# A change to a kernel

A Trainium2 kernel in raw Bass. Each change is traced through the code before it is run; then its result is given, and at the end why.

## The inputs

From the reference program:

~~~python
D_MODEL = 1024
BATCH = 1
SEQ = 1024
DEPTH = 1
MIX_WIDTH = D_MODEL
ATT_WIDTH = MIX_WIDTH // 2
RNN_WIDTH = MIX_WIDTH - ATT_WIDTH
N_ATT_HEADS = 4
ATT_HEAD_DIM = ATT_WIDTH // N_ATT_HEADS
QK_DIM = ATT_HEAD_DIM // 2
N_RNN_BLOCKS = 8
RNN_BLOCK = RNN_WIDTH // N_RNN_BLOCKS
CONV_WIDTH = 4
LRU_C = 8.0
N_GROUPS = 4
EXPERTS_PER_GROUP = 8
N_EXPERTS = N_GROUPS * EXPERTS_PER_GROUP
TOP_K = 2
EXPERT_FF = D_MODEL // 2
Q_BLOCK = 128
MOE_CHUNK = 128
NORM_EPS = 1e-6
HEAD_NORM_EPS = 1e-5
IN_COLS = 3 * ATT_WIDTH + 2 * RNN_WIDTH
kernel_name = 'hymba_diffattn_rglru_hiermoe'
_drawn_inputs = setup_inputs
def setup_inputs(seed: int = 0) -> dict:
    key = jax.random.key(seed)
    ks = jax.random.split(key, 24)
    f32 = jnp.float32
    nrm = lambda k, shape, scale: jax.random.normal(k, shape, f32) * scale
    u = jax.random.uniform(ks[12], (DEPTH, RNN_WIDTH), f32, 0.9, 0.999)
    sa = u ** (1.0 / LRU_C)
    return {
        'x': jax.random.normal(ks[0], (BATCH, SEQ, D_MODEL), f32),
        'mix_norm_w': 1.0 + nrm(ks[1], (DEPTH, D_MODEL), 0.02),
        'w_in': nrm(ks[2], (DEPTH, D_MODEL, IN_COLS), D_MODEL ** -0.5),
        'lambda_q1': nrm(ks[3], (DEPTH, QK_DIM), 0.1),
        'lambda_k1': nrm(ks[4], (DEPTH, QK_DIM), 0.1),
        'lambda_q2': nrm(ks[5], (DEPTH, QK_DIM), 0.1),
        'lambda_k2': nrm(ks[6], (DEPTH, QK_DIM), 0.1),
        'head_norm_w': 1.0 + nrm(ks[7], (DEPTH, ATT_HEAD_DIM), 0.02),
        'conv_w': nrm(ks[8], (DEPTH, CONV_WIDTH, RNN_WIDTH), CONV_WIDTH ** -0.5),
        'conv_b': nrm(ks[9], (DEPTH, RNN_WIDTH), 0.01),
        'w_rgate': nrm(ks[10], (DEPTH, N_RNN_BLOCKS, RNN_BLOCK, RNN_BLOCK), RNN_BLOCK ** -0.5),
        'b_rgate': nrm(ks[11], (DEPTH, RNN_WIDTH), 0.01),
        'w_igate': nrm(ks[13], (DEPTH, N_RNN_BLOCKS, RNN_BLOCK, RNN_BLOCK), RNN_BLOCK ** -0.5),
        'b_igate': nrm(ks[14], (DEPTH, RNN_WIDTH), 0.01),
        'lru_lambda': jnp.log(sa) - jnp.log1p(-sa),
        'w_out': nrm(ks[15], (DEPTH, MIX_WIDTH, D_MODEL), MIX_WIDTH ** -0.5),
        'ffn_norm_w': 1.0 + nrm(ks[16], (DEPTH, D_MODEL), 0.02),
        'w_router_group': nrm(ks[17], (DEPTH, D_MODEL, N_GROUPS), D_MODEL ** -0.5),
        'b_router_group': nrm(ks[18], (DEPTH, N_GROUPS), 0.01),
        'w_router_expert': nrm(ks[19], (DEPTH, D_MODEL, N_EXPERTS), D_MODEL ** -0.5),
        'b_router_expert': nrm(ks[20], (DEPTH, N_EXPERTS), 0.01),
        'w_exp_gate': nrm(ks[21], (DEPTH, N_EXPERTS, D_MODEL, EXPERT_FF), D_MODEL ** -0.5),
        'w_exp_up': nrm(ks[22], (DEPTH, N_EXPERTS, D_MODEL, EXPERT_FF), D_MODEL ** -0.5),
        'w_exp_down': nrm(ks[23], (DEPTH, N_EXPERTS, EXPERT_FF, D_MODEL), EXPERT_FF ** -0.5),
        'final_norm_w': 1.0 + nrm(jax.random.fold_in(key, 99), (D_MODEL,), 0.02),
    }
def setup_inputs(seed=0):
    import zlib
    import numpy as np
    out = dict(_drawn_inputs(seed))
    spreads = {}
    factors = {'lambda_q2': 35.024,
     'b_rgate': 35.199,
     'b_igate': 33.283,
     'b_router_group': 3.235,
     'b_router_expert': 4.45,
     'final_norm_w': 8.156}
    for name, (base, spread) in spreads.items():
        noise = np.random.default_rng([zlib.crc32(name.encode()), seed]).standard_normal(out[name].shape)
        drawn = base * np.exp(spread * noise) if base else spread * noise
        out[name] = __import__('jax').numpy.asarray(drawn.astype(out[name].dtype))
    for name, factor in factors.items():
        out[name] = (out[name] * factor).astype(out[name].dtype)
    return out
~~~

## The kernel

This version passes the check below. Parts that the changes do not touch are left out, as marked.

~~~python
from contextlib import ExitStack
import concourse.bass as bass
from concourse import mybir
P = 128
F32 = mybir.dt.float32
F32R = mybir.dt.float32r
I32 = mybir.dt.int32
U32 = mybir.dt.uint32
ALU = mybir.AluOpType
ACT = mybir.ActivationFunctionType
AX = mybir.AxisListType
SEQ = 1024
D = 1024
KT = D // P
TT = SEQ // P
HALF = 512
HEADS = 4
DH = 128
QK = 64
CT = 4
# ... lines 21 to 23 left out
NG = 4
EPG = 8
NE = NG * EPG
# ... lines 27 to 29 left out
CHUNKS = NE + NX
BIG = 1e30
class Link:
    def __init__(self, eng, sem):
        self.eng, self.sem, self.n, self.i, self.per, self.mark = eng, sem, 0, None, 0, 0
    def loop(self, i, per):
        self.i, self.per, self.mark = i, per, self.n
    def again(self, i):
        assert self.n - self.mark == self.per, (self.n - self.mark, self.per)
        self.n, self.i = self.mark, i
    def end(self, times):
        assert self.n - self.mark == self.per, (self.n - self.mark, self.per)
        self.n, self.i = self.mark + self.per * times, None
# ... lines 43 to 46 left out
def span(start, n):
    return slice(start, start + n) if isinstance(start, int) else bass.ds(start, n)
def split_products(pe, out, lh, ll, rh, rl, start, stop):
# ... lines 50 to 54 left out
    for o, h in zip(out, range(len(out))):
        last = nc_mm(o, ll, rh[h], start=False, stop=stop)
    return last
def project_and_recur(nc, io, persist):
    mixT, qkvT, ident = persist["mixT"], persist["qkvT"], persist["ident"]
    with ExitStack() as ctx:
        sb = lambda name, shape, dt=F32: ctx.enter_context(nc.sbuf_tensor(name, shape, dt))
# ... lines 62 to 75 left out
        ps = [ctx.enter_context(nc.psum_tensor(f"ps_proj{n}", [P, 2, HALF], F32)) for n in range(2)]
        ps_t = [ctx.enter_context(nc.psum_tensor(f"ps_turn{n}", [P, 2, HALF], F32)) for n in range(2)]
# ... lines 78 to 93 left out
        turned = sem("turned")
# ... lines 95 to 155 left out
        def _(act):
# ... lines 157 to 160 left out
            def square(i, c):
                act.wait_ge(x_in[c], i * 16 + 16)
                act.wait_ge(turned, i * 2 + (c + 1))
                link(act.activation(xn_sb[c][:, :], x_sb[c][:, :], ACT.Square,
                                    accum_out=stat[:, 0, bass.ds(i * 2 + c, 1)]))
                act.activation(stat[:, 1, bass.ds(i * 2 + c, 1)], stat[:, 0, bass.ds(i * 2 + c, 1)], ACT.Sqrt,
                               bias=eps[:, 0:1], scale=1.0 / D).then_inc(root_ready, 1)
# ... lines 168 to 187 left out
            def gates(i, c):
# ... lines 189 to 191 left out
                link(act.activation(r_sb[:, :], ps_t[0][:, :, :].rearrange("p a n -> p (a n)"), ACT.Sigmoid,
                                    bias=chan[:, bass.ds(t + 20, 1)]))
                act.activation(i_sb[:, :], ps_t[1][:, :, :].rearrange("p a n -> p (a n)"), ACT.Sigmoid,
                               bias=chan[:, bass.ds(t + 24, 1)]).then_inc(gates_read, 1)
                act.activation(t_sb[:, :], r_sb[:, :], ACT.Tanh, scale=soft[:, 6, bass.ds(t, 1)]).then_inc(tanh_ready, 1)
                act.activation(a_sb[:, :], r_sb[:, :], ACT.Exp, scale=soft[:, 7, bass.ds(t, 1)]).then_inc(tanh_ready, 1)
                act.wait_ge(ratio_ready, t + 1)
                act.activation(t_sb[:, :], t_sb[:, :], ACT.Sqrt).then_inc(sqrt_ready, 1)
                act.activation(mixT[:, bass.ds(t, 1)], mixT[:, bass.ds(t, 1)], ACT.Gelu_apprx_tanh).then_inc(gelu_ready, 1)
# ... lines 201 to 224 left out
        def _(dve):
            link = Link(dve, dve_own)
            dve.sem_inc(x_free, 2)
            dve.sem_inc(w_free, 2)
            dve.sem_inc(lru_done, 1)
# ... lines 230 to 232 left out
            lam = chan[:, 28:32]
# ... lines 234 to 245 left out
            link(dve.scalar_tensor_tensor(out=soft[:, 5, :], in0=soft[:, 5, :], scalar=1.0, in1=soft[:, 3, :],
                                          op0=ALU.add, op1=ALU.mult))
            link(dve.scalar_tensor_tensor(out=soft[:, 5, :], in0=soft[:, 5, :], scalar=2.0, in1=soft[:, 0, :],
                                          op0=ALU.mult, op1=ALU.add))
            link(dve.tensor_scalar(soft[:, 6, :], soft[:, 5, :], 8.0, None, ALU.mult))
            dve.tensor_scalar(soft[:, 7, :], soft[:, 5, :], -8.0, None, ALU.mult).then_inc(soft_ready, 1)
            def scale(i, c):
                dve.wait_ge(root_ready, i * 2 + (c + 1))
                link(dve.reciprocal(stat[:, 2, bass.ds(i * 2 + c, 1)], stat[:, 1, bass.ds(i * 2 + c, 1)]))
# ... lines 255 to 257 left out
                dve.sem_inc(x_free, 1)
                dve.sem_inc(xn_ready, 1)
            def low(i, c):
                dve.wait_ge(hi_out, i * 2 + (c + 1))
                at = bass.ds(i * 2 * P + c * P, P)
                dve.tensor_tensor(hT_lo[:, :, at], ps_t[c][:, :, :].rearrange("p a (k n) -> p (a k) n", n=P),
                                  hT_hi[:, :, at].bitcast(F32), ALU.subtract).then_inc(lo_out, 1)
            dve.wait_ge(norm_w_in, 16)
            with dve.Fori(0, TT // 2) as i:
                link.loop(i, 4)
                scale(i, 0)
                scale(i, 1)
                low(i, 0)
                low(i, 1)
            link.end(TT // 2)
            def split_low(n, c):
                dve.wait_ge(w_hi_ready, n)
                ins = dve.tensor_tensor(w_lo[:, c % 2], w_raw[:, c // 2, :, (c % 2) * P:(c % 2 + 1) * P],
                                        w_hi[:, c % 2].bitcast(F32), ALU.subtract)
                ins.then_inc(w_lo_ready, 1)
                if c % 2 == 1:
                    dve.wait_ge(w_lo_ready, n)
                    dve.sem_inc(w_free, 1)
            def convolve(t):
                x_t = mixT[:, bass.ds(t + 4, 1)].rearrange("p o n -> p (o n)")
                link(dve.tensor_scalar(conv_x[:, :], x_t, chan[:, bass.ds(t + 12, 1)], chan[:, bass.ds(t + 16, 1)],
                                       ALU.mult, ALU.add))
                for back in (1, 2, 3):
                    link(dve.scalar_tensor_tensor(
                        out=conv_x[:, back:], in0=mixT[:, bass.ds(t + 4, 1), 0:SEQ - back].rearrange("p o n -> p (o n)"),
                        scalar=chan[:, bass.ds(t + 4 * (3 - back), 1)],
                        in1=conv_x[:, back:], op0=ALU.mult, op1=ALU.add))
                dve.sem_inc(conv_ready, 1)
            def recur(t):
                dve.wait_ge(tanh_ready, t * 2 + 2)
                link(dve.tensor_tensor(r_sb[:, :], a_sb[:, :], a_sb[:, :], ALU.mult))
                dve.scalar_tensor_tensor(out=t_sb[:, :], in0=r_sb[:, :], scalar=1.0, in1=t_sb[:, :],
                                         op0=ALU.add, op1=ALU.mult).then_inc(ratio_ready, 1)
# ... lines 296 to 298 left out
                link(dve.tensor_tensor_scan(r_sb[:, :], a_sb[:, :], i_sb[:, :], 0.0, ALU.mult, ALU.add))
                dve.wait_ge(gelu_ready, t + 1)
                gate = mixT[:, bass.ds(t, 1)].rearrange("p o n -> p (o n)")
                dve.tensor_tensor(gate, gate, r_sb[:, :], ALU.mult).then_inc(lru_done, 1)
            split_low(1, 0)
            with dve.Fori(0, 2) as i:
                for c in range(4):
                    split_low(i * 4 + (c + 2), (c + 1) % 4)
            with dve.Fori(0, 2) as i:
                link.loop(i, 2 * 8)
# ... lines 309 to 316 left out
            link.end(2)
# ... lines 318 to 320 left out
        def _(pe):
            for free, n in ((turned, 2), (lo_out, 2), (proj_done, 2), (proj_out, 2), (gates_done, 1), (gates_read, 1)):
                pe.sem_inc(free, n)
            pe.wait_ge(rows_in, 80)
            pe.wait_ge(consts, 1)
            pe.transpose(ps[0][:, 0, 0:32], rows[:, :], ident[0:32, 0:32]).then_inc(chan_t, 1)
            def turn(i, c):
                pe.wait_ge(xn_ready, i * 2 + (c + 1))
                pe.wait_ge(lo_out, i * 2 + (c + 1))
                for k in range(KT):
                    last = pe.transpose(ps_t[c][:, k // 4, (k % 4) * P:(k % 4 + 1) * P],
                                        xn_sb[c][:, k * P:(k + 1) * P], ident[:, :])
                last.then_inc(turned, 1)
            with pe.Fori(0, TT // 2) as i:
# ... lines 335 to 337 left out
            def tile(n, c):
                pe.wait_ge(w_lo_ready, n)
                pe.wait_ge(proj_out, n)
                for k in range(KT):
                    last = split_products(pe, [ps[c % 2][:, h, :] for h in range(2)],
# ... lines 343 to 346 left out
                last.then_inc(proj_done, 1)
            def gates(t):
# ... lines 349 to 351 left out
                for g in range(2):
                    for h in range(2):
                        last = pe.matmul(ps_t[g][:, h, :], gate_cur[:, g, :], conv_x[:, h * HALF:(h + 1) * HALF],
                                         start=True, stop=True)
                last.then_inc(gates_done, 1)
            with pe.Fori(0, 2) as i:
                for c in range(4):
                    tile(i * 4 + (c + 1), c)
            with pe.Fori(0, 2) as i:
                for c in range(4):
                    tile(i * 4 + (c + 9), c)
                    if c % 2 == 0:
                        gates(i * 2 + c // 2)
            for c in range(4):
                tile(17 + c, c)
def attend(nc, io, persist):
    mixT, qkvT, ident, head_ss = (persist[n] for n in ("mixT", "qkvT", "ident", "head_ss"))
    with ExitStack() as ctx:
        sb = lambda name, shape, dt=F32: ctx.enter_context(nc.sbuf_tensor(name, shape, dt))
        sem = lambda name: ctx.enter_context(nc.semaphore(name))
        q_parts = sb("q_parts", [P, 2, SEQ], F32R)
        k_parts = sb("k_parts", [P, 2, SEQ], F32R)
# ... lines 374 to 382 stand in the diff
        lam = sb("lam", [P, 8])
        row_max = sb("row_max", [P, TT, 2])
        neg_max = sb("neg_max", [P, TT, 2])
        row_sum = sb("row_sum", [P, TT, 2])
        inv_sum = sb("inv_sum", [P, TT, 2])
        coef = sb("coef", [P, TT])
        ps_s = [ctx.enter_context(nc.psum_tensor(f"ps_s{c}", [P, SEQ], F32)) for c in range(2)]
        ps_t = ctx.enter_context(nc.psum_tensor("ps_t", [P, SEQ], F32))
        ps_o = [ctx.enter_context(nc.psum_tensor(f"ps_o{n}", [P, HALF], F32)) for n in range(2)]
        lam_loaded = sem("lam_loaded")
        lam_sums = sem("lam_sums")
        lam_exp = sem("lam_exp")
        pool_own = sem("pool_own")
        bias_ready = sem("bias_ready")
        v_ready = sem("v_ready")
        qk_high = sem("qk_high")
        qk_split = sem("qk_split")
        qk_in = [sem(f"qk_in{n}") for n in range(3)]
        scores_done = sem("scores_done")
        scores_read = sem("scores_read")
        max_ready = sem("max_ready")
        exp_done = sem("exp_done")
        att_ready = sem("att_ready")
        turned = sem("turned")
        turned_out = sem("turned_out")
        pv_done = sem("pv_done")
        out_scaled = sem("out_scaled")
        out_squared = sem("out_squared")
        dve_own = sem("dve_own2")
        dve_seen = sem("dve_seen")
        block = ctx.enter_context(nc.Block("attend"))
        loads = [(0, TT // 2, slice(HALF, SEQ), True, True), (1, TT - 1, slice(P, HALF), False, True),
                 (1, TT, slice(0, P), False, True), (2, TT, slice(0, HALF), True, False)]
# ... lines 416 to 425 stand in the diff
        def _(sp):
            for n, name in enumerate(("lambda_q1", "lambda_k1", "lambda_q2", "lambda_k2")):
                sp.dma_start(lam_in[:, n, :], io[name][0].partition_broadcast(P)).then_inc(lam_loaded, 16)
            def arrange(n, cols, want_q, want_k):
                for c in range(2):
                    src = slice(QK * c, QK * c + QK)
                    for row in range(2):
                        dst = slice(QK * row, QK * row + QK)
                        if want_k:
                            sp.dma_start(kk[dst, :, c, cols].bitcast(F32), k_parts[src, :, cols].bitcast(F32)
                                         ).then_inc(qk_in[n], 16)
                        if want_q:
                            sp.dma_start(qq[dst, c, cols].bitcast(F32), q_parts[src, row, cols].bitcast(F32)
                                         ).then_inc(qk_in[n], 16)
            sp.wait_ge(qk_split, 2)
            arrange(0, slice(0, SEQ), True, True)
            with sp.Fori(1, HEADS) as h:
                sp.wait_ge(qk_split, h * 2 + 2)
                for n, used, cols, want_q, want_k in loads:
                    sp.wait_ge(scores_done, h * TT + (used - TT))
                    arrange(n, cols, want_q, want_k)
        @block.gpsimd
        def _(pool):
            pool.iota(bias8[:, :], [[8, SEQ]], base=-8 * (SEQ - P), channel_multiplier=-8,
                      allow_small_or_imprecise_dtypes=True).then_inc(pool_own, 1)
            pool.wait_ge(pool_own, 1)
            pool.affine_select(out=bias8[:, :], in_=bias8[:, :], compare_op=ALU.is_ge, fill=-BIG,
                               base=SEQ - P, pattern=[[-1, SEQ]], channel_multiplier=1).then_inc(pool_own, 1)
            pool.wait_ge(pool_own, 2)
            with pool.Fori(0, HEADS) as h:
                pool.wait_ge(scores_read, h * TT + 1)
                pool.sem_inc(pool_own, 1)
                pool.tensor_scalar(bias8[:, :], bias8[:, :], 2.0 ** (-8.0 / HEADS), 1.0,
                                   ALU.mult, ALU.mult).then_inc(bias_ready, 1)
                pool.tensor_copy(vT[:, :], tile(qkvT, h + 8)).then_inc(v_ready, 1)
        @block.scalar
        def _(act):
            act.wait_ge(lam_sums, 2)
            act.activation(lam[:, 2:4], lam[:, 0:2], ACT.Exp).then_inc(lam_exp, 1)
# ... lines 465 to 499 stand in the diff
            dve.sem_inc(scores_read, 1)
            dve.wait_ge(lam_loaded, 64)
            for n in range(2):
                dve.tensor_tensor_reduce(lam_in[:, 2 * n, :], lam_in[:, 2 * n, :], lam_in[:, 2 * n + 1, :], 1.0, 0.0,
                                         ALU.mult, ALU.add, lam[:, n:n + 1]).then_inc(lam_sums, 1)
            dve.wait_ge(lam_exp, 1)
            link(dve.tensor_tensor(lam[:, 4:5], lam[:, 3:4], lam[:, 2:3], ALU.subtract))
            link(dve.tensor_scalar(lam[:, 5:6], lam[:, 4:5], -LAM_INIT, None, ALU.add))
            def split(h):
# ... lines 509 to 554 stand in the diff
                pe.sem_inc(free, n)
            for n in range(1, 3):
                pe.sem_inc(qk_in[n], 16 * dmas[n])
            def scores(h, s):
                if s == 0:
                    for n in range(2):
                        pe.wait_ge(qk_in[n], h * (16 * dmas[n]) + 16 * dmas[n])
                if s == TT // 2:
                    pe.wait_ge(qk_in[2], h * (16 * dmas[2]) + 16 * dmas[2])
                pe.wait_ge(scores_read, h * TT + (s + 1))
                qt = slice(tile_of[s] * P, tile_of[s] * P + P)
                for c in range(2):
                    for part in range(2):
                        for lo in range(0, width[s], HALF):
                            cols = slice(lo, min(lo + HALF, width[s]))
# ... lines 570 to 601 stand in the diff
def tile_steps(eng, emit, link=None, per=0):
    for b in (-1, 0, 1):
        emit(0, b)
    with eng.Fori(0, 2) as i:
        if link:
            link.loop(i, per)
        emit(i, 2)
        emit(i, 3)
    if link:
        link.end(2)
    for b in (6, 7, 8, 9):
        emit(0, b)
def need(eng, sem, value):
    if not isinstance(value, int) or value > 0:
        eng.wait_ge(sem, value)
def mix_out(nc, io, persist):
    mixT, ident, head_ss, logits = (persist[n] for n in ("mixT", "ident", "head_ss", "logits"))
    with ExitStack() as ctx:
        sb = lambda name, shape, dt=F32: ctx.enter_context(nc.sbuf_tensor(name, shape, dt))
# ... lines 621 to 626 left out
        heads_n = sb("heads_n", [P, 2, HEADS * DH])
# ... lines 628 to 632 left out
        head_w = sb("head_w", [P, DH])
        head_r = sb("head_r", [P, HEADS * TT])
# ... lines 635 to 638 left out
        ps_c = [ctx.enter_context(nc.psum_tensor(f"ps_c{n}", [P, HALF], F32)) for n in range(2)]
        ps_y = [ctx.enter_context(nc.psum_tensor(f"ps_y{n}", [P, D], F32)) for n in range(2)]
        ps_h = ctx.enter_context(nc.psum_tensor("ps_h", [P, D], F32))
# ... lines 642 to 668 left out
        def _(sp):
# ... lines 670 to 678 left out
            def emit(a, b):
                if at := stage(a, b, -1):
                    n, half, par = at
                    need(sp, x2_ready, n - 1)
                    sp.dma_start(x_sb[:, par], io["x"][0][span(n * P, P), :]).then_inc(x_in[par], 16)
                if at := stage(a, b, 1):
                    n, half, par = at
                    sp.wait_ge(x2_ready, n + 1)
                    sp.dma_start(persist["x2_d"][span(n * P, P), :], x2_sb[:, par]).then_inc(x2_out[par], 16)
                    sp.wait_ge(hn_ready, n + 1)
                    for copy in range(2):
                        sp.dma_start(persist["hn_d"][copy][span(n * P, P), :], hn_sb[:, par]).then_inc(hn_out[par], 16)
            tile_steps(sp, emit)
# ... lines 692 to 699 left out
        def _(act):
            link = Link(act, act_own)
            act.wait_ge(eps_set, 2)
            act.activation(head_r[:, :], head_ss[:, :], ACT.Sqrt, bias=eps[:, 0:1], scale=1.0 / DH).then_inc(head_root, 1)
            def emit(a, b):
                if at := stage(a, b, -1):
                    n, half, par = at
                    need(act, y_done, n - 1)
                    act.wait_ge(c_turned, n + 1)
                    act.activation(c_hi[:, par, 0:4], ps_c[par][:, :].rearrange("p (k n) -> p k n", n=P),
                                   ACT.Copy).then_inc(c_high, 1)
                    act.activation(c_hi[:, par, 4:8], mixT[:, 0:4, span(n * P, P)], ACT.Copy).then_inc(c_high, 1)
                if isinstance(a, int) and b == -1:
                    for k in k_order:
                        for n, (lo, hi) in enumerate(wout_loads):
                            if k == lo:
                                act.wait_ge(wout_in[n], 16)
                        act.activation(wout_hi[:, k], wout_raw[:, k], ACT.Copy).then_inc(wout_high, 1)
                if at := stage(a, b, 0):
                    n, half, par = at
                    act.wait_ge(x2_ready, n + 1)
                    need(act, hn_out[par], half * 32)
                    need(act, hn_turned, n - 1)
                    link(act.activation(hn_sb[:, par], x2_sb[:, par], ACT.Square, accum_out=stat[:, 0, span(n, 1)]))
                    act.activation(stat[:, 1, span(n, 1)], stat[:, 0, span(n, 1)], ACT.Sqrt, bias=eps[:, 1:2],
                                   scale=1.0 / D).then_inc(root_ready, 1)
                if at := stage(a, b, 1):
                    n, half, par = at
                    act.wait_ge(hn_turned, n + 1)
                    act.wait_ge(routed, n)
                    act.activation(hnT[:, par], ps_h[:, :].rearrange("p (k n) -> p k n", n=P), ACT.Copy).then_inc(hnT_ready, 1)
            tile_steps(act, emit, link, 2)
        @block.vector
        def _(dve):
            link = Link(dve, dve_own)
            dve.sem_inc(logits_ready, 1)
            dve.sem_inc(routed, 1)
# ... lines 737 to 740 left out
            def emit(a, b):
                if at := stage(a, b, -1):
                    n, half, par = at
                    need(dve, c_turned, n - 1)
                    for h in range(HEADS):
                        ins = dve.scalar_tensor_tensor(out=heads_n[:, par, h * DH:(h + 1) * DH],
# ... lines 747 to 749 left out
                    ins.then_inc(heads_ready, 1)
# ... lines 751 to 760 left out
                if at := stage(a, b, 0):
# ... lines 762 to 765 left out
                    dve.tensor_tensor(x2_sb[:, par], ps_y[par][:, :], x_sb[:, par], ALU.add).then_inc(x2_ready, 1)
# ... lines 767 to 770 left out
                if at := stage(a, b, 2):
                    n, half, par = at
                    dve.wait_ge(routed, n + 2)
                    dve.tensor_tensor(logits[:, span(n, 1)].rearrange("p o n -> p (o n)"), ps_c[par][:, 0:NG + NE],
                                      b_rt[:, :], ALU.add).then_inc(logits_ready, 1)
            tile_steps(dve, emit, link, 2)
        @block.tensor
        def _(pe):
            def mix(n, par, js):
                for j in js:
# ... lines 781 to 783 left out
                    mm = split_products(pe, [ps_y[par][:, h * HALF:(h + 1) * HALF] for h in range(2)],
# ... lines 785 to 789 left out
            def emit(a, b):
                own = stage(a, b, 0)
                if own:
                    pe.wait_ge(c_split, own[0] + 1)
                    need(pe, x2_ready, own[0] - 1)
                    mix(own[0], own[2], range(KT // 2))
                if at := stage(a, b, -1):
                    n, half, par = at
                    pe.wait_ge(heads_ready, n + 1)
                    need(pe, c_split, n - 1)
                    need(pe, logits_ready, n - 2)
                    for h in range(HEADS):
                        mm = pe.transpose(ps_c[par][:, h * DH:(h + 1) * DH], heads_n[:, par, h * DH:(h + 1) * DH], ident[:, :])
                    mm.then_inc(c_turned, 1)
                if at := stage(a, b, 2):
                    n, half, par = at
                    pe.wait_ge(hnT_ready, n + 1)
                    if isinstance(n, int):
                        need(pe, logits_ready, n)
                    for k in range(KT):
                        mm = pe.matmul(ps_c[par][:, 0:NG + NE], hnT[:, par, k], w_rt[:, k], start=k == 0, stop=k == KT - 1)
                    mm.then_inc(routed, 1)
                if own:
                    mix(own[0], own[2], range(KT // 2, KT)).then_inc(y_done, 1)
                if at := stage(a, b, 1):
                    n, half, par = at
                    pe.wait_ge(hn_ready, n + 1)
                    need(pe, hnT_ready, n)
                    for k in range(KT):
                        mm = pe.transpose(ps_h[:, k * P:(k + 1) * P], hn_sb[:, par, k * P:(k + 1) * P], ident[:, :])
                    mm.then_inc(hn_turned, 1)
# ... lines 821 to 824 left out
    if isinstance(s, int) and s in (0, NE):
# ... lines 826 to 855 left out
def route(nc, io, persist):
    logits, gates, extra = (persist[n] for n in ("logits", "gates", "extra"))
    with ExitStack() as ctx:
        sb = lambda name, shape, dt=F32: ctx.enter_context(nc.sbuf_tensor(name, shape, dt))
# ... lines 860 to 879 left out
        before = sb("before", [P, NX, NE])
# ... lines 881 to 895 left out
        ps = ctx.enter_context(nc.psum_tensor("ps_pos", [P, HALF], F32))
        ps_e = ctx.enter_context(nc.psum_tensor("ps_entry", [P, HALF], F32))
# ... lines 898 to 1012 left out
        def _(pe):
# ... lines 1014 to 1019 left out
            for n in range(2 * TT):
                mm = pe.matmul(ps_e[:, 0:CHUNKS], at_place[:, n, :], in_chunk[:, n, :], start=n == 0, stop=n == 2 * TT - 1)
# ... lines 1022 to 1024 left out
def experts(nc, io, persist):
    ident, extra = persist["ident"], persist["extra"]
# ... lines 1027 to 1029 left out
    with ExitStack() as ctx:
        sb = lambda name, shape, dt=F32: ctx.enter_context(nc.sbuf_tensor(name, shape, dt))
# ... lines 1032 to 1045 left out
        ps_y = ctx.enter_context(nc.psum_tensor("ps_y5", [P, 2, HALF], F32))
        ps_t = ctx.enter_context(nc.psum_tensor("ps_t5", [P, 2, HALF], F32))
# ... lines 1048 to 1085 left out
        def turn_x(pe, q, par):
            for k in range(KT):
                mm = pe.transpose(ps_t[:, k // 4, (k % 4) * P:(k % 4 + 1) * P], x_sb[:, par, k * P:(k + 1) * P], ident[:, :])
# ... lines 1089 to 1101 left out
        def turn_h(pe, q, n):
            pe.wait_ge(q.h_ready, n + 1)
            for f in range(FT):
                mm = pe.transpose(ps_t[:, 0, f * P:(f + 1) * P], h_sb[:, f * P:(f + 1) * P], ident[:, :])
# ... lines 1106 to 1137 left out
        def _(sp):
            def emit(s, half, par):
                if has(s, -2):
                    sp.wait_ge(m.split_low, unit_number(s, KT))
                    load_gate_up(sp, io, persist, m, s + 2, par)
                if has(s, 2):
                    await_y(sp, m, half - 1, par)
                if has(s, -1) and not (isinstance(s, int) and s == 0):
                    sp.wait_ge(m.split_low, unit_number(s, UNITS))
                    load_down(sp, io, persist, m, s + 1, 1 - par)
                if isinstance(s, int) and s == NE - 1:
                    sp.wait_ge(m.split_low, unit_number(s, KT))
                    sp.dma_start(x2_all(persist), persist["x2_d"].rearrange("(t p) n -> p t n", p=P)
                                 ).then_inc(persist["x2_in"], 16)
# ... lines 1152 to 1180 left out
        def _(act):
            def emit(s, half, par):
                for u in range(UNITS):
                    if u == 1 and has(s):
                        x_high(act, m, s, par)
                    if u == 1 and has(s, 1):
                        act.wait_ge(m.units_done, unit_number(s - 1, KT))
                        need(act, m.h_ready, s - 1)
                        silu(act, m, 1 - par)
                    if u == KT + 1 and has(s, 1):
                        h_high(act, m, s - 1)
                    if u < KT and has(s):
                        if u == 0:
                            act.wait_ge(m.gu_in[par], half * 32 + 32)
                        high(act, m, unit_number(s, u), slot(s, u), u, par)
                    if u >= KT and has(s, 1):
                        if u == KT:
                            act.wait_ge(m.d_in[1 - par], (half + par) * 16)
                        high(act, m, unit_number(s, u), slot(s, u), u, 1 - par)
# ... lines 1200 to 1214 left out
        def _(dve):
# ... lines 1216 to 1220 left out
            def emit(s, half, par):
                for u in range(UNITS):
                    if u == 1 and has(s):
                        x_low(dve, m, s, par)
                    if u == 1 and has(s, 1):
                        hidden(dve, m, s - 1, 1 - par)
                    if u == 5 and has(s, 2):
                        take(s - 2, par)
                    if u == KT + 1 and has(s, 1):
                        h_low(dve, m, s - 1)
                    if (u < KT and has(s)) or (u >= KT and has(s, 1)):
                        low(dve, m, unit_number(s, u), slot(s, u), u, par if u < KT else 1 - par)
# ... lines 1233 to 1247 left out
        def _(pe):
# ... lines 1249 to 1253 left out
            def emit(s, half, par):
                if isinstance(s, int) and s == 0:
                    turn_next(0, 0, 0)
                for u in range(KT):
                    if u == KT // 2 and has(s, 1):
                        turn_h(pe, m, s - 1)
                    if has(s):
                        if u == 0:
                            pe.wait_ge(m.x_ready, s + 1)
                            need(pe, m.h_ready, s - 1)
                        products(pe, m, unit_number(s, u), slot(s, u), gate_up[par], x_hi[:, par, u], x_lo[:, par, u],
                                 u == 0, u == KT - 1)
                if has(s, -1):
                    turn_next(s + 1, half + par, 1 - par)
                if has(s, 1):
                    pe.wait_ge(m.h_split, s)
                    need(pe, m.y_ready, s - 1)
                    for f in range(FT):
                        products(pe, m, unit_number(s, KT + f), slot(s, KT + f), rows_y, h_hi[:, f], h_lo[:, f],
                                 f == 0, f == FT - 1)
# ... lines 1274 to 1287 left out
def combine(nc, io, persist, out):
    gates, x2_in, x2_sb = persist["gates"], persist["x2_in"], x2_all(persist)
    with ExitStack() as ctx:
        sb = lambda name, shape, dt=F32: ctx.enter_context(nc.sbuf_tensor(name, shape, dt))
# ... lines 1292 to 1324 left out
        def _(dve):
            link = Link(dve, dve_own)
            def add(t):
# ... lines 1328 to 1346 left out
        def _(act):
            link = Link(act, act_own)
            act.wait_ge(eps_set, 1)
            for t in range(TT):
                act.wait_ge(sum_ready, t + 1)
                link(act.activation(y_sb[:, 0, t], x2_sb[:, t], ACT.Square, accum_out=stat[:, 0, t:t + 1]))
                act.activation(stat[:, 1, t:t + 1], stat[:, 0, t:t + 1], ACT.Sqrt, bias=eps[:, 0:1],
                               scale=1.0 / D).then_inc(root_ready, 1)
def build(nc, io, out):
    with ExitStack() as ctx:
        persist = {
            "ident": ctx.enter_context(nc.sbuf_tensor("ident", [P, P], F32)),
        }
        persist["head_ss"] = ctx.enter_context(nc.sbuf_tensor("head_ss", [P, HEADS * TT], F32))
        persist["logits"] = ctx.enter_context(nc.sbuf_tensor("logits", [P, TT, NG + NE], F32))
        persist["gates"] = ctx.enter_context(nc.sbuf_tensor("gates", [P, 2, TT], F32))
        persist["extra"] = ctx.enter_context(nc.sbuf_tensor("extra", [P, NX + 1], I32))
        persist["x2_d"] = nc.dram_tensor("x2_d", (SEQ, D), F32).ap()
        persist["hn_d"] = nc.dram_tensor("hn_d", (2, SEQ, D), F32).ap()
        persist["y_d"] = nc.dram_tensor("y_d", (2 * SEQ, D), F32).ap()
        persist["entries"] = ctx.enter_context(nc.sbuf_tensor("entries", [P, CHUNKS], I32))
        with nc.sbuf_tensor("mixT", [P, 2 * CT, SEQ], F32) as mixT:
            persist["mixT"] = mixT
            with nc.sbuf_tensor("qkvT", [P, 12, SEQ], F32) as qkvT:
# ... lines 1371 to 1374 left out
        persist["x2_in"] = ctx.enter_context(nc.semaphore("x2_in"))
        with ExitStack() as moe:
            persist["gu_raw"] = moe.enter_context(nc.sbuf_tensor("gu_raw", [P, 2, 2, KT, FF], F32))
            persist["d_raw"] = moe.enter_context(nc.sbuf_tensor("d_raw", [P, 2, FT, D], F32))
            persist["main_sems"] = StepSems(lambda name: moe.enter_context(nc.semaphore(name)), "main", 2)
# ... lines 1380 to 1400 left out
~~~

## The check

Each version is built for the chip and then run in the instruction-level simulator with its race detector on. The run must end, and the outputs must be finite and agree with the reference within bounds. A version can fail by a data race, a semaphore race, a deadlock, NaN or inf, wrong values, a read of memory that it has not written, or a refusal by the build. The simulator fills memory that was never written with NaN and refuses most reads of bytes that still belong to an earlier tile.

## Change 1, to the kernel above

~~~diff
--- before.py
+++ after.py
@@ -374,9 +374,9 @@
         qq = sb("qq", [P, 2, SEQ], F32R)
         kk = sb("kk", [P, 2, 2, SEQ], F32R)
         vT = sb("vT", [P, SEQ])
-        v_nat = sb("v_nat", [P, TT, DH])
+        v_nat = sb("v_nat", [P, HEADS, TT, DH])
         bias8 = sb("bias8", [P, SEQ])
-        prob = sb("prob", [P, 3, 2, SEQ])
+        prob = sb("prob", [P, 4, 2, SEQ])
         attT = sb("attT", [P, 2, SEQ])
         junk = sb("junk", [P, 2, DH])
         lam_in = sb("lam_in", [P, 4, QK])
@@ -416,10 +416,29 @@
         dmas = [8, 8, 4]
         width = [(TT - s) * P for s in range(TT)]
         tile_of = [TT - 1 - s for s in range(TT)]
-        def heads(eng, body):
-            with eng.Fori(0, HEADS - 1) as h:
-                body(h, False)
-            body(HEADS - 1, True)
+        def pipeline(eng, emit, link=None, per=0):
+            for s in range(TT):
+                emit(0, s)
+            with eng.Fori(1, HEADS - 1) as h:
+                if link:
+                    link.loop(h - 1, per)
+                for s in range(TT):
+                    emit(h, s)
+            if link:
+                link.end(HEADS - 2)
+            for s in range(TT):
+                emit(HEADS - 1, s)
+            for s in range(4):
+                emit(HEADS, s)
+        def behind(h, s, k):
+            head, e = (h, s - k) if s >= k else (h - 1, s - k + TT)
+            return None if isinstance(h, int) and not 0 <= head < HEADS else (h * TT + (s - k), head, e)
+        def last(h):
+            return isinstance(h, int) and h >= HEADS - 1
+        def turn_number(h, s):
+            return h * (TT + 1) + (s if s else -1)
+        def v_number(h):
+            return 1 if isinstance(h, int) and h == 0 else h * (TT + 1)
         def tile(tensor, n):
             return tensor[:, span(n, 1)].rearrange("p o n -> p (o n)")
         @block.sync
@@ -465,35 +484,33 @@
             def split(h):
                 act.activation(q_parts[:, 0], tile(qkvT, h), ACT.Copy).then_inc(qk_high, 1)
                 act.activation(k_parts[:, 0], tile(qkvT, h + 4), ACT.Copy).then_inc(qk_high, 1)
-            def body(h, last):
-                for s in range(TT + 4):
-                    if s == 0:
-                        act.wait_ge(turned, h * (TT + 1) + 1)
-                        act.wait_ge(pv_done, h * TT + 2)
-                        act.activation(v_nat[:, :, :], ps_t[:, :].rearrange("p (k n) -> p k n", n=P),
-                                       ACT.Copy).then_inc(turned_out, 1)
-                    if 2 <= s < TT + 2:
-                        e = s - 2
-                        act.wait_ge(turned, h * (TT + 1) + (e + 2))
-                        act.wait_ge(pv_done, h * TT + (e + 1))
-                        act.activation(attT[:, e % 2, 0:width[e]], ps_t[:, 0:width[e]], ACT.Copy).then_inc(turned_out, 1)
-                    if s < TT:
-                        act.wait_ge(max_ready, h * TT + (s + 1))
-                        for c in range(2):
-                            ins = act.activation(prob[:, s % 3, c, 0:width[s]], prob[:, s % 3, c, 0:width[s]], ACT.Exp,
-                                                 bias=neg_max[:, s, c:c + 1], scale=QK ** -0.5,
-                                                 accum_out=row_sum[:, s, c:c + 1])
-                        ins.then_inc(exp_done, 1)
-                    if s == TT - 3 and not last:
-                        split(h + 1)
-                    if s >= 4:
-                        e = s - 4
-                        act.wait_ge(out_scaled, h * TT + (e + 1))
-                        act.activation(junk[:, e % 2], ps_o[e % 2][:, 0:DH], ACT.Square, scale=inv_sum[:, e, 0:1],
-                                       accum_out=head_ss[:, span(h * TT + tile_of[e], 1)]
-                                       ).then_inc(out_squared, 1)
+            def emit(h, s):
+                if s == 1 and not (isinstance(h, int) and h == HEADS):
+                    act.wait_ge(turned, v_number(h))
+                    act.activation(v_nat[:, span(h, 1)].rearrange("p o k n -> p (o k) n"),
+                                   ps_t[:, :].rearrange("p (k n) -> p k n", n=P), ACT.Copy).then_inc(turned_out, 1)
+                if at := behind(h, s, 2):
+                    n, head, e = at
+                    act.wait_ge(turned, turn_number(h, s))
+                    act.wait_ge(pv_done, n + 1)
+                    act.activation(attT[:, e % 2, 0:width[e]], ps_t[:, 0:width[e]], ACT.Copy).then_inc(turned_out, 1)
+                if at := behind(h, s, 0):
+                    n, head, e = at
+                    act.wait_ge(max_ready, n + 1)
+                    for c in range(2):
+                        ins = act.activation(prob[:, e % 4, c, 0:width[e]], prob[:, e % 4, c, 0:width[e]], ACT.Exp,
+                                             bias=neg_max[:, e, c:c + 1], scale=QK ** -0.5,
+                                             accum_out=row_sum[:, e, c:c + 1])
+                    ins.then_inc(exp_done, 1)
+                if s == TT - 3 and not last(h):
+                    split(h + 1)
+                if at := behind(h, s, 4):
+                    n, head, e = at
+                    act.wait_ge(out_scaled, n + 1)
+                    act.activation(junk[:, e % 2], ps_o[e % 2][:, 0:DH], ACT.Square, scale=inv_sum[:, e, 0:1],
+                                   accum_out=head_ss[:, span(head * TT + tile_of[e], 1)]).then_inc(out_squared, 1)
             split(0)
-            heads(act, body)
+            pipeline(act, emit)
         @block.vector
         def _(dve):
             link = Link(dve, dve_own)
@@ -509,46 +526,40 @@
                 dve.wait_ge(qk_high, h * 2 + 2)
                 dve.tensor_tensor(q_parts[:, 1], tile(qkvT, h), q_parts[:, 0].bitcast(F32), ALU.subtract).then_inc(qk_split, 1)
                 dve.tensor_tensor(k_parts[:, 1], tile(qkvT, h + 4), k_parts[:, 0].bitcast(F32), ALU.subtract).then_inc(qk_split, 1)
-            def body(h, last):
-                for s in range(TT + 4):
-                    if s < TT:
-                        if s == 0:
-                            dve.wait_ge(bias_ready, h + 1)
-                        dve.wait_ge(scores_done, h * TT + (s + 1))
-                        dve.sem_inc(dve_seen, 1)
-                        b = bias8[:, SEQ - width[s]:SEQ]
-                        dve.tensor_tensor_reduce(prob[:, s % 3, 0, 0:width[s]], ps_s[0][:, 0:width[s]], b, 1.0, -3e38,
-                                                 ALU.add, ALU.max, row_max[:, s, 0:1])
-                        link(dve.tensor_tensor_reduce(prob[:, s % 3, 1, 0:width[s]], ps_s[1][:, 0:width[s]], b, 1.0,
-                                                      -3e38, ALU.add, ALU.max, row_max[:, s, 1:2]))
-                        dve.sem_inc(scores_read, 1)
-                        dve.tensor_scalar(neg_max[:, s, :], row_max[:, s, :], -(QK ** -0.5), None,
-                                          ALU.mult).then_inc(max_ready, 1)
-                    if 1 <= s < TT + 1:
-                        e = s - 1
-                        dve.wait_ge(exp_done, h * TT + (e + 1))
-                        link(dve.reciprocal(inv_sum[:, e, :], row_sum[:, e, :]))
-                        link(dve.scalar_tensor_tensor(out=coef[:, e:e + 1], in0=row_sum[:, e, 0:1], scalar=lam[:, 5:6],
-                                                      in1=inv_sum[:, e, 1:2], op0=ALU.mult, op1=ALU.mult))
-                        dve.scalar_tensor_tensor(out=prob[:, e % 3, 0, 0:width[e]], in0=prob[:, e % 3, 1, 0:width[e]],
-                                                 scalar=coef[:, e:e + 1], in1=prob[:, e % 3, 0, 0:width[e]],
-                                                 op0=ALU.mult, op1=ALU.add).then_inc(att_ready, 1)
-                    if s == TT - 3 and not last:
-                        split(h + 1)
-                    if s >= 4:
-                        e = s - 4
-                        dve.wait_ge(pv_done, h * TT + (e + 3))
-                        qt = slice(tile_of[e] * P, tile_of[e] * P + P)
-                        o = mixT[:, span(h + 4, 1), qt]
-                        dve.tensor_scalar(o.rearrange("p o n -> p (o n)"), ps_o[e % 2][:, 0:DH], inv_sum[:, e, 0:1], None,
-                                          ALU.mult).then_inc(out_scaled, 1)
+            def emit(h, s):
+                if at := behind(h, s, 0):
+                    n, head, e = at
+                    if s == 0:
+                        dve.wait_ge(bias_ready, h + 1)
+                    dve.wait_ge(scores_done, n + 1)
+                    dve.sem_inc(dve_seen, 1)
+                    b = bias8[:, SEQ - width[e]:SEQ]
+                    dve.tensor_tensor_reduce(prob[:, e % 4, 0, 0:width[e]], ps_s[0][:, 0:width[e]], b, 1.0, -3e38,
+                                             ALU.add, ALU.max, row_max[:, e, 0:1])
+                    link(dve.tensor_tensor_reduce(prob[:, e % 4, 1, 0:width[e]], ps_s[1][:, 0:width[e]], b, 1.0,
+                                                  -3e38, ALU.add, ALU.max, row_max[:, e, 1:2]))
+                    dve.sem_inc(scores_read, 1)
+                    dve.tensor_scalar(neg_max[:, e, :], row_max[:, e, :], -(QK ** -0.5), None,
+                                      ALU.mult).then_inc(max_ready, 1)
+                if at := behind(h, s, 1):
+                    n, head, e = at
+                    dve.wait_ge(exp_done, n + 1)
+                    link(dve.reciprocal(inv_sum[:, e, :], row_sum[:, e, :]))
+                    link(dve.scalar_tensor_tensor(out=coef[:, e:e + 1], in0=row_sum[:, e, 0:1], scalar=lam[:, 5:6],
+                                                  in1=inv_sum[:, e, 1:2], op0=ALU.mult, op1=ALU.mult))
+                    dve.scalar_tensor_tensor(out=prob[:, e % 4, 0, 0:width[e]], in0=prob[:, e % 4, 1, 0:width[e]],
+                                             scalar=coef[:, e:e + 1], in1=prob[:, e % 4, 0, 0:width[e]],
+                                             op0=ALU.mult, op1=ALU.add).then_inc(att_ready, 1)
+                if s == TT - 3 and not last(h):
+                    split(h + 1)
+                if at := behind(h, s, 4):
+                    n, head, e = at
+                    dve.wait_ge(pv_done, n + 3)
+                    o = mixT[:, span(head + 4, 1), tile_of[e] * P:tile_of[e] * P + P]
+                    dve.tensor_scalar(o.rearrange("p o n -> p (o n)"), ps_o[e % 2][:, 0:DH], inv_sum[:, e, 0:1], None,
+                                      ALU.mult).then_inc(out_scaled, 1)
             split(0)
-            with dve.Fori(0, HEADS - 1) as h:
-                link.loop(h, 3 * TT)
-                body(h, False)
-            link.again(HEADS - 1)
-            body(HEADS - 1, True)
-            link.end(HEADS)
+            pipeline(dve, emit, link, per=3 * TT)
         @block.tensor
         def _(pe):
             for free, n in ((turned_out, 1), (pv_done, 2), (out_squared, 2)):
@@ -570,32 +581,32 @@
                             mm = pe.matmul(ps_s[c][:, cols], qq[:, c, qt], kk[:, part, c, cols], start=part == 0,
                                            stop=part == 1)
                 mm.then_inc(scores_done, 1)
-            def body(h, last):
-                for s in range(TT + 3):
-                    if s < TT:
-                        scores(h, s)
-                    if s == 0:
-                        pe.wait_ge(turned_out, h * (TT + 1) + 1)
-                        pe.wait_ge(v_ready, h + 1)
-                        for k in range(TT):
-                            mm = pe.transpose(ps_t[:, k * P:(k + 1) * P], vT[:, k * P:(k + 1) * P], ident[:, :])
-                        mm.then_inc(turned, 1)
-                    if 2 <= s < TT + 2:
-                        e = s - 2
-                        pe.wait_ge(att_ready, h * TT + (e + 1))
-                        pe.wait_ge(turned_out, h * (TT + 1) + (e + 2))
-                        for k in range(TT - e):
-                            mm = pe.transpose(ps_t[:, k * P:(k + 1) * P], prob[:, e % 3, 0, k * P:(k + 1) * P], ident[:, :])
-                        mm.then_inc(turned, 1)
-                    if s >= 3:
-                        e = s - 3
-                        pe.wait_ge(turned_out, h * (TT + 1) + (e + 3))
-                        pe.wait_ge(out_squared, h * TT + (e + 1))
-                        for k in range(TT - e):
-                            mm = pe.matmul(ps_o[e % 2][:, 0:DH], attT[:, e % 2, k * P:(k + 1) * P], v_nat[:, k, :],
-                                           start=k == 0, stop=k == TT - e - 1)
-                        mm.then_inc(pv_done, 1)
-            heads(pe, body)
+            def emit(h, s):
+                if behind(h, s, 0):
+                    scores(h, s)
+                if s == 1 and not (isinstance(h, int) and h == HEADS):
+                    pe.wait_ge(turned_out, v_number(h))
+                    pe.wait_ge(v_ready, h + 1)
+                    for k in range(TT):
+                        mm = pe.transpose(ps_t[:, k * P:(k + 1) * P], vT[:, k * P:(k + 1) * P], ident[:, :])
+                    mm.then_inc(turned, 1)
+                if at := behind(h, s, 2):
+                    n, head, e = at
+                    pe.wait_ge(att_ready, n + 1)
+                    pe.wait_ge(turned_out, turn_number(h, s))
+                    for k in range(TT - e):
+                        mm = pe.transpose(ps_t[:, k * P:(k + 1) * P], prob[:, e % 4, 0, k * P:(k + 1) * P], ident[:, :])
+                    mm.then_inc(turned, 1)
+                if at := behind(h, s, 3):
+                    n, head, e = at
+                    pe.wait_ge(turned_out, (turn_number(h, s - 1) if s else turn_number(h - 1, TT - 1)) + 1)
+                    pe.wait_ge(out_squared, n + 1)
+                    for k in range(TT - e):
+                        mm = pe.matmul(ps_o[e % 2][:, 0:DH], attT[:, e % 2, k * P:(k + 1) * P],
+                                       v_nat[:, span(head, 1), k, :].rearrange("p o n -> p (o n)"),
+                                       start=k == 0, stop=k == TT - e - 1)
+                    mm.then_inc(pv_done, 1)
+            pipeline(pe, emit)
 def stage(a, b, k):
     n, half, par = a * 2 + (b - k), a + (b - k) // 2, (b - k) % 2
     return None if isinstance(a, int) and not 0 <= n < TT else (n, half, par)
~~~

### Trace

1. Hunks in order.
 - Buffers: `v_nat` becomes `[P, HEADS, TT, DH]` (4 KiB to 16 KiB per partition); `prob` goes from 3 to 4 slots (24 KiB to 32 KiB).
 - `heads` is replaced by `pipeline`: head 0 unrolled, `Fori(1, HEADS - 1)`, head 3 unrolled, then four steps with h = HEADS. New helpers are `behind`, `last`, `turn_number`, `v_number`.
 - Scalar queue: `body` becomes `emit`. The V copy moves to s == 1 and loses its `pv_done` wait; semaphores `turned`, `turned_out`, `pv_done`, `max_ready`, `exp_done`, `out_scaled`, `out_squared`.
 - Vector queue: the same stages with offsets 0, 1, 4; `prob` modulo 4; Link per 24.
 - Tensor queue: V turn at s == 1, att turns at offset 2, products at offset 3, with new `turned_out` thresholds.

2. Space. The large buffers in KiB: mixT 32, qkvT 48, q_parts 8, k_parts 8, qq 8, kk 16, vT 4, v_nat 16, bias8 4, prob 32, attT 8, junk 1, lam_in 1. That is 186. The persistent tiles and the small statistics add under 3. The Trainium skill's SBUF page gives about 208 KiB usable, so there is room.

3. `prob` slots. The vector queue writes slot e % 4 for unit n after `scores_done >= n + 1`. Can unit n-4 still be unread? PE issues `scores` for n at its step n, and the turn of n-3 came at step n-1, so the turn of n-4 came earlier still. The TensorE page states that matmuls start and complete in program order, so the count covers that turn. Across heads 8 % 4 = 0, so slots continue evenly. No fault.

4. `v_nat` and `vT`. Head h writes its own `v_nat` slice, so dropping `act.wait_ge(pv_done, h * TT + 2)` leaves no overwritten reader. PE reads slice `head` at offset 3, after a `turned_out` wait for a later attT copy. The pool refills `vT` for head h after `scores_read >= 8h + 1`. With the seed of 1, that means all 8 scores of head h-1 were read, and the V turn at step 1 of head h-1 precedes its `scores` for step 2 on PE. Ordered.

5. Link counts. In head 0 the vector queue makes 8 links for scores and 2 for each of 7 units at offset 1, 22 in all. A looped head makes 8 + 16 = 24, matching `per=3 * TT`. `link.loop(h - 1, per)` starts at index 0, and `link.end(HEADS - 2)` counts two trips. The assertion holds.

6. Turn numbering in the early heads, by PE issue order.
 - h=0: s=1 V is turn 1 and `v_number(0)` = 1. s=2 (e=0) is turn 2 and `turn_number(0,2)` = 2. s=7 (e=5) is turn 7.
 - h=1: s=0 (e=6) is turn 8 and `turn_number(1,0)` = 9 - 1 = 8. s=1 V is turn 9 and `v_number(1)` = 9. s=1 (e=7) is turn 10 and the formula gives 10. s=2 gives 11.
 - The scalar queue emits V before the att copy at s=1 too, so both sides agree.
 - `turned_out` is seeded with 1, so turn N needs N - 1 copies plus 1, which is N. `pe.wait_ge(turned_out, turn_number(h, s))` is exact here.

7. The middle trip h=2: s=0 gives 17, V gives 18, s=1 gives 19, s=2 gives 20. The order runs on from head 1, whose s=7 turn is 16. Head 3: s=0 is 26, V is 27, s=1 is 28, s=2 is 29, s=7 is 34. All match.

8. The other thresholds. The attT copy waits `pv_done >= n + 1`. Seeded with 2, this means products through n-2 are done, the last reader of that parity. The output scaling waits `n + 3`, which is product n itself. PE's product waits one above the number of its att turn: at s=0, `turn_number(h - 1, 7) + 1` = 9(h-1) + 8, and the turn of e=5 is 9(h-1) + 7. These hold for heads 0 to 3.

9. The drain, h = 4. `for s in range(4): emit(HEADS, s)`. At s=0, `behind(4, 0, 2)` gives head 3, e=6, n=30; `turn_number(4,0)` = 35, the next turn after 34. It passes.

 At s=1, both queues skip V by `not (isinstance(h, int) and h == HEADS)`. `behind(4, 1, 2)` still gives head 3, e=7, n=31. That turn is therefore number 36. What does the formula give? `h * (TT + 1) + (s if s else -1)` = 4 * 9 + 1 = 37. The step between s=0 and s=1 assumes a V turn in between, and there is none here.

10. Can `turned_out` reach 37 in any other way? The printed incrementers are PE's seed, `(turned_out, 1)`, and the two scalar copies. Before this wait PE has made 35 turns, so the scalar queue can make at most 35 copies: 1 + 35 = 36. PE stops at `pe.wait_ge(turned_out, 37)`.

 The scalar queue at the same step has `act.wait_ge(turned, 37)`, while `turned` is 35 and PE cannot issue turn 36. Even if it did, the total would be 4 * 9 = 36. Neither queue can move the other. The next PE product at (4, 2) would ask `turn_number(4, 1) + 1` = 38, also out of reach.

11. Does anything stop the run before that? At (1, 0) PE waits `att_ready >= 7`, which the vector queue produces at (0, 7). At (1, 1) it waits `v_ready >= 2`, which needs only the reads of head 0's scores. At (1, 0) the vector queue waits `pv_done >= 7`, five products beyond the seed, the fifth issued at (0, 7). No cycle appears there. `inv_sum[:, e]` is rewritten for the next head at n + 9, after `exp_done` for unit n + 8, which the scalar queue issues after the square of unit n. The new operands are unit slices with the singleton dimension merged, and partitions stay in dim 0. ScalarE may read PSUM and write SBUF as before.

12. Weighing. The slots, seeds and in-loop counts agree through head 3. The drain step (4, 1) asks for a 37th turn where only 36 exist, on both sides of the handshake and on every schedule. The forecast is a hang with PE stopped at `turned_out >= 37` and the scalar queue at `turned >= 37`.

Verdict before the run: it deadlocks (chance of passing: 3 in 100).

### Result

The version deadlocked.

~~~text
DeadlockException: Deadlock detected!
simulate(): machine quiescent with 9 timeline(s) still parked — deadlock:
  Core 0: PE waits for ACT, ACT waits for PE.
  The program has branches, so an instruction said to be still to come may never run.
  Core 0: PE is stuck at I-3168 (Matmult, kernel.py:598): turned_out (Sem152) is 36 and must be >= 37. ACT I-1978 (Activation, kernel.py:496) would add 1, but comes 1 instruction after I-1977, where ACT is stuck.
  Core 0: ACT is stuck at I-1977 (EventSemaphore, just before kernel.py:496): turned (Sem151) is 35 and must be >= 37. PE I-3168 (Matmult, kernel.py:598) would add 1, but PE is stuck at it.
  Core 0: SP is stuck at I-3188 (EventSemaphore, just before kernel.py:681): barrier_Pool_Activation_PE_DVE_SP_release (Sem97) is 0 and must be >= 1. PL I-3191 (EventSemaphore, just before kernel.py:708) would add 4, but comes 1 instruction after I-3190, where PL is stuck; 4 more instructions would add to it.
  Core 0: PL is stuck at I-3190 (EventSemaphore, just before kernel.py:708): barrier_Pool_Activation_PE_DVE_SP_gather (Sem96) is 1 and must be >= 4. SP I-4231 (Drain, just before kernel.py:862) would add 1, but comes 49 instructions after I-3188, where SP is stuck; 18 more instructions would add to it.
  Core 0: DVE is stuck at I-2518 (TensorScalar
~~~

## Trying a fix

Steps 9 and 10 found this fault. The message matches at (4, 1): PE needs `turned_out` 37 and has 36, ACT needs `turned` 37 and has 35. `turn_number` must omit head 4's absent V turn, which also corrects the product's 38 at (4, 2).

~~~diff
--- before.py
+++ after.py
@@ -437,5 +437,6 @@
             return isinstance(h, int) and h >= HEADS - 1
         def turn_number(h, s):
-            return h * (TT + 1) + (s if s else -1)
+            before_v = s == 0 or (isinstance(h, int) and h == HEADS)
+            return h * (TT + 1) + (s - 1 if before_v else s)
         def v_number(h):
             return 1 if isinstance(h, int) and h == 0 else h * (TT + 1)
~~~

With h = 4 the turns become 35 and 36, and the products at (4, 0), (4, 1) and (4, 2) wait for 35, 36 and 37, the last being the seed plus 36 copies. The last scaling needs `pv_done` 34, which is 2 + 32. Thresholds for heads 0 to 3 are unchanged and no buffer grows. The remaining risk is a fault in later phases that the deadlock hid, which looks small. Chance of passing: 93 in 100.

The patched version passed the check.

The run confirms that the drain now ends and that no race, wrong value or refusal lay behind the deadlock in the simulator; the patched version was not run on a chip. The patch cures the fault, since each drain wait now asks for the count its own turn or product needs. It adds no order and gives up no overlap and no part of the change.

## Why change 1 failed

A threshold computed in closed form must cover the events that the wait needs, counted from the start of the program, and must not ask for one that cannot come until the wait opens. The rule comes from the code's own counts. In the passing kernel each `body` held its own V turn and all eight attention turns, so no drain head existed. A chip would hang too (not run): the scalar queue's wait asks for a 37th turn where only 36 exist, and PE's wait asks for the 36th copy, which is the copy of the very turn that the wait holds back.

The trace in hindsight. The forecast was right, and steps 9 and 10 decided it. The word "next" in step 10 is loose, since PE's product at (4, 1), which asks 36, comes before the one at (4, 2). Step 12 is wrong to say that both sides ask for a 37th turn: that holds for `turned`, but `turned_out` 37 is the seed plus 36 copies, and only 35 copies can come before PE's wait. The recounts agree: 22 links in head 0 and 24 per trip, turns 8, 9, 10 in head 1, 34 at the end of head 3, 186 KiB of large buffers. The pass of the patched version settles in the simulator the doubts closed in steps 3, 4, 5 and 11 on slots, `v_nat`, Link counts and earlier cycles. The trace named no second fault, and none showed.

To carry over. When a pipeline across loop trips gets a drain that skips one of the counted events, recount every closed-form semaphore threshold in the drain from the events actually issued there, not only in the first and middle trips.
